# A change to a kernel

A Trainium2 kernel in Tile. Each change is traced through the code before it is run; then its result is given, and at the end why.

## The inputs

From the reference program:

~~~python
D_MODEL = 1024
BATCH = 1
SEQ = 2048
DEPTH = 1
GRID_W = 64
NA_W = D_MODEL // 2
NA_HEAD_DIM = 64
NA_HEADS = NA_W // NA_HEAD_DIM
NA_KH = 8
NA_KW = 16
ML_W = D_MODEL // 2
ML_HEADS = 4
ML_HEAD_DIM = ML_W // ML_HEADS
MIX_W = NA_W + ML_W
ML_CHUNK = 64
CONV_W = 5
EPS = 1e-6
IN_SPLITS = (NA_W,) * 4 + (ML_W,) * 5 + (ML_HEADS,) * 4
IN_W = 4 * NA_W + 5 * ML_W + 4 * ML_HEADS
HEAD_DIM = 64
MIX_WIDTH = D_MODEL
FOURIER_WIDTH = MIX_WIDTH // 2
ATTN_WIDTH = MIX_WIDTH - FOURIER_WIDTH
N_FOURIER_GROUPS = FOURIER_WIDTH // HEAD_DIM
N_SLOTS = ATTN_WIDTH // HEAD_DIM
DILATED_CONFIGS = ((128, 1), (512, 4), (2048, 16))
N_CFG = len(DILATED_CONFIGS)
N_ATTN_HEADS = N_SLOTS * N_CFG
QKV_WIDTH = N_ATTN_HEADS * HEAD_DIM
IN_WIDTH = 2 * FOURIER_WIDTH + 3 * QKV_WIDTH + ATTN_WIDTH
SPLIT_POINTS = tuple(int(p) for p in np.cumsum([FOURIER_WIDTH, FOURIER_WIDTH, QKV_WIDTH, QKV_WIDTH, QKV_WIDTH]))
NORM_EPS = 1e-6
MASK_VALUE = -1e30
_drawn_inputs = setup_inputs
def setup_inputs(seed=0):
    out = dict(first_inputs(seed))
    for name, value in second_inputs(seed + 1).items():
        if name != "x":
            out[name + "_2"] = value
    return out
def setup_inputs(seed=0):
    import zlib
    import numpy as np
    out = dict(_drawn_inputs(seed))
    spreads = {}
    factors = {'b_ada': 3.652,
     'norm_w': 2.731,
     'conv_b': 8.0,
     'rpb': 8.0,
     'ml_norm_w': 3.635,
     'norm_w_2': 6.355,
     'q_norm_w_2': 8.0,
     'k_norm_w_2': 8.0}
    for name, (base, spread) in spreads.items():
        noise = np.random.default_rng([zlib.crc32(name.encode()), seed]).standard_normal(out[name].shape)
        drawn = base * np.exp(spread * noise) if base else spread * noise
        out[name] = __import__('jax').numpy.asarray(drawn.astype(out[name].dtype))
    for name, factor in factors.items():
        out[name] = (out[name] * factor).astype(out[name].dtype)
    return out
~~~

## The kernel

This version passes the check below. Parts that the changes do not touch are left out, as marked.

~~~python
from contextlib import ExitStack
import numpy as np
import concourse.bass as bass
import concourse.tile as tile
from concourse import bass_isa, mybir
from concourse._compat import with_exitstack
F32 = mybir.dt.float32
F16 = mybir.dt.float16
BF = mybir.dt.bfloat16
I32 = mybir.dt.int32
AF = mybir.ActivationFunctionType
OP = mybir.AluOpType
AX = mybir.AxisListType
PSUM = bass.MemoryType.PSUM
T = 2048
D = 1024
NT = T // 128
KT = D // 128
EPS = 1e-6
# ... lines 20 to 24 left out
def merge(*streams):
    streams = [list(x) for x in streams if x]
    total = [sum(c for c, _ in x) or 1.0 for x in streams]
    done = [0.0] * len(streams)
    pos = [0] * len(streams)
    out = []
    while True:
        best = None
        for i, x in enumerate(streams):
            if pos[i] < len(x):
                f = (done[i] + 0.5 * x[pos[i]][0]) / total[i]
                if best is None or f < best[0]:
                    best = (f, i)
        if best is None:
            return out
        i = best[1]
        out.append(streams[i][pos[i]])
        done[i] += streams[i][pos[i]][0]
        pos[i] += 1
# ... lines 44 to 51 left out
class Arena:
# ... lines 53 to 55 left out
    def take(self, want, top=False):
        n = -(-want // 32) * 32
        fit = [i for i, (o, m) in enumerate(self.free) if m >= n]
        if not fit:
            raise MemoryError(f"{n} words, free {self.free}")
        i = fit[-1 if top else 0]
        o, m = self.free[i]
        if m == n:
            self.free.pop(i)
        else:
            self.free[i] = (o, m - n) if top else (o + n, m - n)
        return Buf(self, o + m - n if top else o, n, want)
# ... lines 68 to 81 left out
    def done(self):
        self.a.give(self.o, self.n)
class Ring:
    def __init__(self, arena, n, words):
        self.all = arena.take(n * words)
        o = self.all.o
        self.b = [Buf(arena, o + i * words, words) for i in range(n)]
        self.i = -1
    def next(self):
        self.i += 1
        return self.b[self.i % len(self.b)]
    def done(self):
        self.all.done()
@with_exitstack
def tile_kernel(ctx: ExitStack, tc: tile.TileContext, A, out):
    nc = tc.nc
    pe, act, dve, pool, sp = nc.tensor, nc.scalar, nc.vector, nc.gpsimd, nc.sync
    big = ctx.enter_context(tc.tile_pool(name="big", bufs=1))
    sm = ctx.enter_context(tc.tile_pool(name="sm", bufs=4))
    dram = ctx.enter_context(tc.tile_pool(name="dram", bufs=1, space=bass.MemoryType.DRAM))
# ... lines 102 to 108 stand in the diff
        if name in DBG:
            return DBG[name]
        return dram.tile(shape, dt, name=name)
    vh_d = dbuf("vh_d", [T, 1024], F16)
    o_na = dbuf("o_na", [T, 512])
    y_d = dbuf("y_d", [T, D])
# ... lines 115 to 117 left out
    ub_d = dbuf("ub_d", [8, T])
    gate_d = dbuf("gate_d", [1, D])
    x2_d = dbuf("x2_d", [T, D])
    u_d = dbuf("u_d", [T, 512])
    f_d = dbuf("f_d", [T, 512])
    a_d = [dbuf(f"a_d{c}", [T, 4, 132]) for c in range(3)]
    def pj():
        return ps.tile([128, 512], F32, tag="pj", name="pj", bufs=2)
    def p2():
        return ps.tile([128, 1024], F32, tag="s", name="s", bufs=2)
    def pt():
        return ps.tile([128, 512], F32, tag="pt", name="pt", bufs=2)
    def st():
        return wk.tile([128, 512], F32, tag="st", name="st", bufs=3)
    def sq_dump():
        return st().bitcast(BF)
    def mm(o, l, r, first, last, **k):
        LAST[0] = pe.matmul(o, lhsT=l, rhs=r, start=first, stop=last, **k)
    def mark(s):
        MARKS.append((s, LAST[0].ins.name))
    def stt(o, a, s, b, op0, op1, e=None):
        (e or dve).scalar_tensor_tensor(o, a, s, b, op0=op0, op1=op1)
    def tt(o, a, b, op, e=None):
        (e or dve).tensor_tensor(out=o, in0=a, in1=b, op=op)
    def ts(o, a, s1, s2, op0, op1=None, e=None):
        if op1 is None:
            (e or dve).tensor_scalar(o, a, s1, None, op0=op0)
        else:
            (e or dve).tensor_scalar(o, a, s1, s2, op0=op0, op1=op1)
    def bcast(ap, n=128):
        return bass.AP(tensor=ap.tensor, offset=ap.offset, ap=[[0, n]] + [list(p) for p in ap.ap])
    def small(tag, n, bufs=2, dt=F32):
        return sm.tile([128, n], dt, tag=tag, name=tag, bufs=bufs)
    def tiles(ap):
        return ap.rearrange("(t p) c -> p t c", p=128)
    def const(name, shape, src):
        t = big.tile(shape, src.dtype, name=name)
        sp.dma_start(out=t, in_=src)
# ... lines 156 to 177 stand in the diff
        ts(m, am, lo, 1e30, OP.max, OP.min)
        ts(p.bitcast(I32), m.bitcast(I32), 0x7F800000, None, OP.bitwise_and)
        ts(s_out.bitcast(I32), p.bitcast(I32), -1, (254 + up) << 23, OP.mult, OP.add)
        ts(u_out, p, 2.0 ** -up, None, OP.mult)
    class WUnit:
        def __init__(self, src, cols, uh, mult=None, rows=None):
            self.src, self.cols, self.uh, self.mult, self.rows = src, cols, uh, mult, rows
            self.n = sum(n for _, n in cols)
        def load(self):
            self.raw = ar.take(KT * self.n, True)
            self.rv = self.raw.t[:, :KT * self.n].rearrange("p (k n) -> p k n", n=self.n)
            v = self.src.rearrange("(k p) c -> p k c", p=128)
            o = 0
            for c0, n in self.cols:
                sp.dma_start(out=self.rv[:, :, o:o + n], in_=v[:, :, c0:c0 + n])
                o += n
        def prep(self):
            step = min(KT, max(1, 1024 // self.n))
            ch = [(k, min(KT, k + step)) for k in range(0, KT, step)]
            L = []
            def begin():
                self.am = small("am", 8)
            L.append(begin)
            for i, (a, b) in enumerate(ch):
# ... lines 202 to 208 stand in the diff
                    else:
                        dve.tensor_reduce(out=self.am[:, a:b], in_=v, axis=AX.X, op=OP.max,
                                          apply_absolute_value=True)
                L.append(f)
            def scale():
                m, r = small("wm", 1), small("wr", 1)
                n = len(ch)
                if self.rows is not None:
                    n = KT
                    tt(self.am, self.am, self.rows[1], OP.mult)
                dve.tensor_reduce(out=m, in_=self.am[:, :n], axis=AX.X, op=OP.max)
                pool.partition_all_reduce(r, m, 128, bass_isa.ReduceOp.max)
                self.s, self.u, self.c = small("ws", 1, 4), small("wu", 1, 4), small("wc", 1, 8)
                if self.rows is None:
                    self.mx = small("wx", 1, 4)
# ... lines 224 to 253 left out
        def stream(self):
            return [(0.01, self.load), (8.0, lambda: None)] + self.prep()
        def now(self):
            self.load()
            run(self.prep())
        def done(self):
            self.pair.done()
    def run(L):
        for _, f in L:
            f()
    def mm_list(kind, a, w, c0, c1):
# ... lines 265 to 270 left out
        for k in range(KT):
            wh, wl = w.hi[:, k, c0:c1], w.lo[:, k, c0:c1]
            hh, hl = HP[:, 0, k, sl], HP[:, 1, k, sl]
# ... lines 274 to 278 left out
    def group(kind, a, w, evac, c0=0, c1=None, parts=3):
        box = {}
        L = []
        per = 24 // parts
        n = 512 if kind == "ch" else (c1 or w.n) - c0
        for q in range(parts):
            def f(q=q):
                if q == 0:
                    box["p"] = pj()
                o = box["p"][:, :n]
                ops = mm_list(kind, a, w, c0, c1 or w.n)
                for i in range(per * q, per * q + per):
                    mm(o, ops[i][0], ops[i][1], i == 0, i == 23)
                if q == parts - 1:
                    evac(a, box["p"][:, :n])
            L.append((per * (n / 2.4 + 2.5), f))
        return L
    def tok_groups(w, evac, c0=0, c1=None, ts_=range(NT)):
# ... lines 297 to 301 left out
        sp.dma_start_transpose(out=dst, in_=src)
    def put_h(t, hh):
        turn(HP.rearrange("p s k n -> p (s k) n")[:, :, 128 * t:128 * t + 128], hh.rearrange("p s c -> p (s c)"))
# ... lines 305 to 310 left out
        sp.dma_start(out=xt[t], in_=A["x"][t * 128:(t + 1) * 128, :])
# ... lines 312 to 315 left out
    sp.dma_start(out=badb.t[:, :2048], in_=bcast(A["b_ada"][0:2048]))
    sp.dma_start(out=nwb.t[:, :1024], in_=bcast(A["norm_w"]))
    uh1 = big.tile([128, 1], F32, name="uh1")
    W = {}
# ... lines 320 to 339 left out
        act.activation(sq_dump(), xt[t], AF.Square, accum_out=ssq[:, t:t + 1])
        rsqrt(rx[:, t:t + 1], ssq[:, t:t + 1], 1.0 / D, EPS)
    def rows_build(t):
# ... lines 343 to 345 left out
        hh = hhr.next().h.rearrange("p (s c) -> p s c", s=2)
# ... lines 347 to 351 left out
    csil = big.tile([128, 8], F32, name="csil")
    ce = small("ce", 8, 1)
    act.activation(ce, ccol, AF.Exp, scale=-1.0)
# ... lines 355 to 362 left out
        sp.dma_start(out=ad[:, :2048], in_=A["w_ada"][k * 128:(k + 1) * 128, 0:2048])
# ... lines 364 to 381 left out
    act.activation(arow, arow, AF.Copy, scale=s1_)
    act.activation(brow_, brow_, AF.Copy, scale=s1_)
# ... lines 384 to 386 left out
    hhr = Ring(ar, 2, 1024)
# ... lines 388 to 391 left out
        sp.dma_start(out=r, in_=bcast(b_in[col:col + 256]))
        return r
    def v_evac(w, row, dst, c0):
        def f(t, p):
            s = st()[:, :w.n]
            stt(s, p, w.c, row, OP.mult, OP.add)
            sp.dma_start(out=dst[t * 128:(t + 1) * 128, c0:c0 + w.n], in_=s)
        return f
    LN = 14 * float(np.log(2.0))
    class Na:
# ... lines 402 to 425 left out
        def project(self, g):
            L = []
            for i in range(2):
                def evac(g, p, i=i):
                    s = st()
                    act.activation(s, p, AF.Identity, scale=self.c[:, i:i + 1], bias=self.b[:, i:i + 1])
                    d = (self.q, self.k)[i].h.rearrange("p (s t) -> p s t", s=2)
                    sl = slice(512 * g, 512 * g + 512)
                    dve.tensor_copy(out=d[:, 0, sl], in_=s)
                    tt(d[:, 1, sl], s, d[:, 0, sl], OP.subtract)
                L += group("ch", g, W["qk", self.p], evac, 128 * i, 128 * i + 128)
            return L
        def load(self):
# ... lines 439 to 460 left out
        def steps(self):
            S = {}
# ... lines 463 to 469 left out
            def a(i):
                R0, n, inner, c = geo(i)
                sp_ = [p2(), p2()]
                for x, y in ((0, 0), (0, 1), (1, 0)):
                    for n0, n1 in ((0, 512), (512, n)):
                        if n1 <= n0:
                            continue
                        for h in range(2):
                            hs = slice(64 * h, 64 * h + 64)
                            mm(sp_[h][:, n0:n1], q[hs, x, 128 * i:128 * i + 128],
                               kk[hs, y, 64 * R0 + n0:64 * R0 + n1], x + y == 0, x == 1)
                for h in range(2):
                    sc, nm, sm_ = scr.next().t, small("nm", 2, 6), small("sme", 1, 8)
                    b = self.bt[h].t
                    bb = b[:, 1024:1600] if inner else b[:, 64 * c:64 * c + 512]
                    dve.tensor_tensor_reduce(out=sc[:, :n], in0=sp_[h][:, :n], in1=bb, op0=OP.add, op1=OP.min,
                                             accum_out=nm[:, 0:1], scale=self.nu, scalar=3e38)
# ... lines 487 to 493 stand in the diff
                    S[i, h] = (PT, sm_)
            def c(h):
                def f(i):
                    R0, n, inner, cc = geo(i)
                    PT, sm_ = S.pop((i, h))
                    o = pt()
                    nt = -(-n // 128)
                    for t in range(nt):
                        kp = min(128, n - 128 * t)
                        for x, y in ((0, 0), (0, 1), (1, 0)):
                            mm(o[:, 0:64], PT[0:kp, 5 * x + t, :], self.V4[0:kp, R0 // 2 + t, h, y],
                               t + x + y == 0, t == nt - 1 and x == 1)
                    rs = small("rs", 1, 4)
                    dve.reciprocal(rs, sm_)
                    if h == 0:
                        S["o", i] = wk.tile([128, 134], F32, tag="o2", name="os", bufs=4)
# ... lines 510 to 516 left out
        def done(self):
            for s in [self.q, self.k, self.v] + self.bt:
                s.done()
# ... lines 520 to 522 left out
    sp.dma_start(out=rv, in_=bcast(b_in[1024:1536]))
# ... lines 524 to 534 left out
        sp.dma_start(out=vh_d[t * 128:(t + 1) * 128, :].rearrange("p (h s d) -> p h s d", h=8, s=2), in_=o)
# ... lines 536 to 541 left out
    for t in range(NT):
        def nxt(t=t):
# ... lines 544 to 560 left out
    scr, phr, ptr = Ring(ar, 4, 576), Ring(ar, 3, 640), Ring(ar, 4, 640)
# ... lines 562 to 564 left out
    def gate_groups():
# ... lines 566 to 569 left out
        def evac(t, p):
            stt(G[:, 16 * t:16 * t + 16], p, W["g"].c, grow, OP.mult, OP.add)
# ... lines 572 to 575 left out
    def mv_groups(i):
        box = {}
        def evac(t, p):
            if "r" not in box:
                box["r"] = v_evac(W["mv", i], brow(3072 + 256 * i), v_ml, 256 * i)
            box["r"](t, p)
        return tok_groups(W["mv", i], evac) + [(1.0, W["mv", i].done)]
    for p in range(4):
        if p < 3:
            fill = [(1.0, na[p + 1].pre)]
            for g in range(4):
                fill += na[p + 1].project(g)
            fill += [(1.0, W["qk", p + 1].done)]
            if p < 2:
                nx = W["qk", p + 2].stream()
            else:
                nx = W["mv", 0].stream()
# ... lines 593 to 599 stand in the diff
            W["qk", 0].done()
        na[p].done()
    mark("ml0")
    for b_ in (scr, phr, ptr):
        b_.done()
    scr, ptr = Ring(ar, 4, 516), Ring(ar, 2, 512)
    gsl = ar.take(1200)
    ubr, cnb = Ring(ar, 2, 512), ar.take(516)
    G = gsl.t[:, 0:288]
    COL = gsl.t[:, 288:800].rearrange("p (q n h d) -> p q n h d", q=4, n=NT, h=4)
# ... lines 610 to 612 left out
    class Ml:
        def __init__(self, h):
            self.h = h
        def project(self):
# ... lines 617 to 630 left out
            for i in range(2):
                def evac(g, p, i=i):
                    act.activation(self.qk[i].t[:, 2 + 512 * g:514 + 512 * g], p, AF.Identity, scale=w.c,
                                   bias=bmqk[:, 4 * i + h:4 * i + h + 1])
# ... lines 635 to 651 left out
        def tr(self):
# ... lines 653 to 659 left out
            def f(g):
                p = pt()
                for j in range(4):
                    c0 = 128 * (4 * g + j)
                    pe.transpose(p[:, 128 * j:128 * j + 128], self.qk[1].t[:, c0:c0 + 128], ident)
                act.activation(self.kt.t[:, 512 * g:512 * g + 512], p, AF.Copy, scale=128.0 ** -0.5)
# ... lines 666 to 668 left out
        def steps(self):
# ... lines 670 to 672 left out
            S = {}
# ... lines 674 to 679 left out
            def a(n):
# ... lines 681 to 687 left out
                for d in range(2):
                    c0 = 128 * ch[d]
# ... lines 690 to 707 left out
            def b(n):
# ... lines 709 to 711 left out
                X = buf[:, 256:514].rearrange("p (d e) -> p d e", d=2)
                cur = box.get("cn")
                new = cnb.t[:, 258 * (n % 2):258 * (n % 2) + 258].rearrange("p (d e) -> p d e", d=2)
                for d in range(2):
                    c0 = 128 * ch[d]
# ... lines 717 to 873 left out
    def gate_tanh(key, col0, dst, full):
        def one(i):
            box = {}
            w = W[key, i]
            def evac(t, p):
                if "r" not in box:
                    box["r"] = brow(col0 + 256 * i)
                z = st()
                stt(z[:, 0:256], p, w.c, box["r"], OP.mult, OP.add)
                act.activation(z[:, 256:512], z[:, 0:256], AF.Tanh, scale=0.5)
                o = z[:, 256:512]
                if full:
                    stt(z[:, 0:256], o, 1.0, z[:, 0:256], OP.add, OP.mult)
                    o = z[:, 0:256]
                sp.dma_start(out=dst[128 * t:128 * t + 128, 256 * i:256 * i + 256], in_=o)
            return tok_groups(w, evac) + [(1.0, w.done)]
        return one
    def na_gate(i):
        box = {}
        w = W["nz", i]
        def evac(t, p):
            if t == 0:
                box["r"] = brow(1536 + 256 * i)
            sl = slice(128 * t, 128 * t + 128)
            z, o = st(), rows2.next().t
            sp.dma_start(out=o, in_=o_na[sl, 256 * i:256 * i + 256])
            stt(z[:, 0:256], p, w.c, box["r"], OP.mult, OP.add)
            act.activation(z[:, 256:512], z[:, 0:256], AF.Tanh, scale=0.5)
            stt(z[:, 0:256], z[:, 256:512], 1.0, z[:, 0:256], OP.add, OP.mult)
            stt(o, z[:, 0:256], 0.5, o, OP.mult, OP.mult)
            sp.dma_start(out=y_d[sl, 256 * i:256 * i + 256], in_=o)
        return tok_groups(w, evac) + [(1.0, w.done)]
# ... lines 906 to 908 left out
    run(gate_groups() + [(1.0, W["g"].done)])
    run(merge(ml[0].project(), gate_rows(), W["o", 0].stream()))
    mark("ml")
    run(merge(og(0), ml[0].tr(), W["o", 1].stream()))
    plan = [
        merge(og(1), W["mq", 1].stream()) + merge(ml[1].project(), W["z", 0].stream()),
# ... lines 915 to 921 stand in the diff
        others = [plan[h]]
        if h:
            run(ml[h].tr())
            others.append(ml[h - 1].post())
        run(merge(ml[h].steps(), *others))
# ... lines 927 to 953 stand in the diff
    stt(nw2a, nw2, -1.0, nw2, OP.mult, OP.max)
    def unit2(cols):
        return WUnit(w2, cols, UH2, rows=(nw2, nw2a))
    class Mix:
# ... lines 958 to 963 stand in the diff
            pow2(am, s, u, 14)
            yy = self.yy.next().h.rearrange("p (s c) -> p s c", s=2)
            act.activation(yy[:, 0], y, AF.Copy, scale=s)
# ... lines 967 to 984 stand in the diff
    fnb = ar.take(1024)
    fnr = fnb.t
    sp.dma_start(out=fnr, in_=bcast(A["final_norm_w"]))
    mark("p10")
    xr, yr = Ring(ar, 5, 1024), Ring(ar, 2, 1024)
    yyr, ytr, hhr = Ring(ar, 1, 1024), Ring(ar, 2, 1024), Ring(ar, 1, 1024)
    mix = Mix(wo, yyr, ytr)
    X = {}
    def res(ap, e):
        return ap[128 * e:128 * e + 128]
    def o_loady(t):
        y = yr.next().t[:, :1024]
        sp.dma_start(out=y, in_=res(y_d, t))
        X[t] = y
    def o_split(t):
        mix.split(t, X.pop(t))
# ... lines 1001 to 1023 stand in the diff
        sp.dma_start(out=res(u_d, t), in_=s)
    def u_group(t):
# ... lines 1026 to 1033 stand in the diff
        r.done()
    mark("four")
    qk4r, ops, ub0 = Ring(ar, 1, 1024), Ring(ar, 1, 1280), ar.take(7936)
    scr, phr, ptr = Ring(ar, 3, 512), Ring(ar, 2, 512), Ring(ar, 3, 512)
    uw = []
    for i in range(12):
        c, p = divmod(i, 4)
        o = 512 * c + 128 * p
        uw.append(unit2([(1024 + o, 128), (2560 + o, 128), (4096 + o, 128)]))
    uw[0].load()
    KS, VS = 2.0 ** 11, 2.0 ** -20
    C1, C2, C3 = (float(np.cos(2 * np.pi * j / 16)) for j in (1, 2, 3))
    ftb = ar.take(2944)
    sp.dma_start(out=ftb.t, in_=A["ftab"])
# ... lines 1048 to 1051 left out
    ABs = ar.take(1024)
# ... lines 1053 to 1055 left out
    ab = ar.take(512)
    cs_t = ab.t[:, 0:256]
    sp.dma_start(out=cs_t, in_=A["dft64"])
    wf = ab.t[:, 256:512].rearrange("p (t d) -> p t d", d=64)
    sp.dma_start(out=wf, in_=A["w_fourier_2"].rearrange("(t p) d -> p t d", p=128))
    for ct in range(4):
        p = pt()
        mm(p[:, 0:64], cs_t[:, 0:128], wf[:, ct], True, True)
        mm(p[:, 64:128], cs_t[:, 128:256], wf[:, ct], True, True)
        for g in range(2):
            gs_ = slice(64 * g, 64 * g + 64)
            dve.tensor_copy(out=AA[gs_, ct, 64 * g:64 * g + 64], in_=p[gs_, 0:64])
            ts(BB[gs_, ct, 64 * g:64 * g + 64], p[gs_, 64:128], -1.0, None, OP.mult)
    ab.done()
    run(uw[0].prep())
    psx.close()
    ps = psx.enter_context(tc.tile_pool(name="ps2", bufs=1, space=PSUM))
    def p1():
        return ps.tile([128, 512], F32, tag="s1", name="s1", bufs=4)
    class Four:
        def __init__(self, ct):
            self.ct = ct
        def steps(self):
            ct = self.ct
            Ls = []
            B = {}
            def blk(x, j0, j1=None):
                return x[:, 128 * j0:128 * (j0 + 1 if j1 is None else j1)]
            def load():
                self.U = ar.take(2048)
                B["U"] = self.U.t
                sp.dma_start(out=self.U.t.rearrange("p (t c) -> p t c", t=NT),
                             in_=tiles(u_d)[:, :, 128 * ct:128 * ct + 128])
            Ls.append((1, load))
            def s1():
                self.G = ar.take(2048)
                B["G"] = self.G.t
                U, G_ = B["U"], B["G"]
# ... lines 1094 to 1096 left out
            def s2():
                U, G_ = B["U"], B["G"]
                tt(blk(U, 0, 4), blk(G_, 0, 4), blk(G_, 4, 8), OP.add)
                tt(blk(U, 4, 8), blk(G_, 0, 4), blk(G_, 4, 8), OP.subtract)
                tt(blk(G_, 12, 14), blk(U, 0, 2), blk(U, 2, 4), OP.add)
                tt(blk(G_, 4), blk(U, 0), blk(U, 2), OP.subtract)
                tt(blk(G_, 0), blk(G_, 12), blk(G_, 13), OP.add)
                tt(blk(G_, 8), blk(G_, 12), blk(G_, 13), OP.subtract)
                tt(blk(G_, 12), blk(U, 1), blk(U, 3), OP.subtract)
                tt(blk(U, 0), blk(U, 5), blk(U, 7), OP.subtract)
                tt(blk(U, 1), blk(U, 5), blk(U, 7), OP.add)
                stt(blk(G_, 2), blk(U, 0), C2, blk(U, 4), OP.mult, OP.add)
                stt(blk(G_, 6), blk(U, 0), -C2, blk(U, 4), OP.mult, OP.add)
                stt(blk(G_, 10), blk(U, 1), C2, blk(U, 6), OP.mult, OP.add)
                stt(blk(G_, 14), blk(U, 1), C2, blk(U, 6), OP.mult, OP.subtract)
            Ls.append((2000, s2))
            def s3():
# ... lines 1114 to 1120 stand in the diff
                stt(e, p2_, C2, b0, OP.mult, OP.add)
                stt(f, p2_, -C2, b0, OP.mult, OP.add)
                ts(g, p3_, C3, None, OP.mult)
# ... lines 1124 to 1126 left out
                tt(blk(G_, 1), e, g, OP.add)
                tt(blk(G_, 7), e, g, OP.subtract)
                tt(blk(G_, 3), f, h, OP.add)
                tt(blk(G_, 5), f, h, OP.subtract)
            Ls.append((2000, s3))
            def s3b():
                U, G_ = B["U"], B["G"]
                q1, q2, q3 = (blk(U, j) for j in range(3, 6))
                b4 = blk(U, 12)
# ... lines 1136 to 1148 left out
            def s4(k1):
                G_ = B["G"]
# ... lines 1151 to 1178 left out
            def s5(g):
                p = pt()
                for i in range(4):
                    c0 = 512 * g + 128 * i
# ... lines 1183 to 1195 left out
    class Dil:
# ... lines 1197 to 1202 left out
        def project(self):
            w = uw[self.i]
            Ls = []
            S = {}
            r, nb, L = self.r, self.nb, self.L
            nk = 128 if nb == 1 else 512
            def pre():
# ... lines 1210 to 1235 left out
                S["qr"] = qr
            Ls.append((1.0, pre))
            def evac(n, t, p):
                j = n % 4
                if j == 0:
                    S["qk"] = qk4r.next().t[:, :1024].rearrange("p (j c) -> p j c", j=4)
                    S["ss"] = small("ss16", 16)
                act.activation(S["qk"][:, j], p[:, 0:256], AF.Copy, scale=w.c)
                sq = st()[:, 0:256]
                act.activation(sq, p[:, 0:256], AF.Square, scale=w.c)
                v = p[:, 256:384].rearrange("p (h d) -> p h d", h=2)
                hi, lo = self.V4[:, n, :, 0], self.V4[:, n, :, 1]
                act.activation(hi, v, AF.Copy, scale=VS)
                stt(lo, v, VS, hi, OP.mult, OP.subtract)
                dve.tensor_reduce(out=S["ss"][:, 4 * j:4 * j + 4], in_=sq.rearrange("p (h d) -> p h d", d=64),
                                  axis=AX.X, op=OP.add)
                if j == 3:
                    rr = small("rr16", 16)
                    rsqrt(rr, S["ss"], 1.0 / 64, EPS)
                    kc = rr.rearrange("p (j x) -> p j x", x=4)[:, :, 2:4]
                    ts(kc, kc, KS, None, OP.mult)
                    split(n // 4, S["qk"], rr)
            def split(c, qk, rr):
                h16 = qk.rearrange("p j (h d) -> p (j h) d", d=64)
                tt(h16, h16, rr[:, :, None].to_broadcast([128, 16, 64]), OP.mult)
                q, k = qk[:, :, 0:128], qk[:, :, 128:256]
                tt(q, q, S["qr"][:, None, :].to_broadcast([128, 4, 128]), OP.mult)
                o = ops.next().h
                oq = o[:, 0:1024].rearrange("p (h j x d) -> p j h x d", h=2, j=4, x=2)
                ok = o[:, 1024:2560].rearrange("p (j x d) -> p j x d", j=4, d=64)
                q, k = (x.rearrange("p j (h d) -> p j h d", d=64) for x in (q, k))
                for h in range(2):
                    act.activation(oq[:, :, h, h], q[:, :, h], AF.Copy)
                    tt(oq[:, :, h, 1 - h], q[:, :, h], oq[:, :, h, h], OP.subtract)
                act.activation(ok[:, :, 0:4:2], k, AF.Copy)
                act.activation(ok[:, :, 1:4:2], k, AF.Copy)
                tt(ok[:, :, 4:6], k, ok[:, :, 0:4:2], OP.subtract)
                e, n0 = divmod(512 * c, L)
                q0 = e * self.Lq + self.Lq - L + n0
                for h in range(2):
                    if r == 16:
                        d = self.Q[:, h, 512 * c:512 * c + 512]
                    else:
                        d = self.Q[:, h, q0:q0 + 512]
                    turn(d.rearrange("p (j n) -> p j n", j=4), o[:, 512 * h:512 * h + 512])
                turn(self.K[:, 4 * c:4 * c + 4].rearrange("p t x n -> p (t x) n"), o[:, 1024:2560])
                if nb > 1 and n0 + 512 == L:
                    q0 = e * self.Lq
                    pool.tensor_copy(out=self.Q[:, :, q0:q0 + 64], in_=self.Q[:, :, q0 + L:q0 + L + 64])
            for e in range(r):
                for n in range(nb):
                    Ls += group("tok", (e + 128 * r * n, r), w, lambda t, p, n=e * nb + n: evac(n, t, p))
            Ls.append((1.0, w.done))
            return Ls
        def steps(self):
            r, L, nb = self.r, self.L, self.nb
            nw = 1 if nb == 1 else 2
            W_ = 128 * nw
            items = [(e, i) for e in range(r) for i in range(nb)]
            S = {}
            bs = self.b[:, :(128 if nb == 1 else 512)]
            def key_tiles(e, i):
                if nb == 1:
                    return [e]
                return [e * nb, e * nb + nb - 1] if i == 0 else [e * nb + i - 1, e * nb + i]
            def span(it, x, hs=slice(0, 128)):
                a = key_tiles(*it)
                if len(a) == 1:
                    return self.K[hs, a[0], x, :]
                return self.K[hs, a[0]:a[1] + 1:a[1] - a[0], x, :]
            def query(it, h, hs=slice(0, 128)):
                q0 = it[0] * self.Lq + 128 * it[1]
                return self.Q[hs, h, q0:q0 + 128]
            def a(it):
                s = [p1(), p1()]
                o = wk.tile([128, 134], F32, tag="o2", name="o2", bufs=4)
                P = scr.next().t
                for h in range(2):
                    sv = s[h][:, 0:W_]
                    if nw == 2:
                        sv = sv.rearrange("p (t n) -> p t n", t=2)
                    mm(sv, query(it, h), span(it, h), True, False)
                    hs = slice(64 * h, 64 * h + 64)
                    mm(sv, query(it, h, hs), span(it, 2, hs), False, True)
                var = 256 if nb > 1 and it[1] == 0 else 0
                for h in range(2):
                    co = W_ * h
                    dve.tensor_tensor_reduce(out=P[:, co:co + W_], in0=s[h][:, 0:W_], in1=bs[:, var:var + W_],
                                             op0=OP.add, op1=OP.min, accum_out=o[:, 130 + h:131 + h],
                                             scale=self.un[:, h:h + 1], scalar=3e38)
                ts(o[:, 132:134], o[:, 130:132], LN, None, OP.add)
                for h in range(2):
                    co = W_ * h
                    act.activation(P[:, co:co + W_], P[:, co:co + W_], AF.Exp, scale=-1.0,
# ... lines 1330 to 1336 stand in the diff
            def c(it):
                e, i = it
                PT, o = S.pop(it)
                p = pt()
                kt = key_tiles(*it)
                for h in range(2):
                    ov = p[:, 64 * h:64 * h + 64]
                    for j, t in enumerate(kt):
                        for x, y in ((0, 0), (0, 1), (1, 0)):
                            mm(ov, PT[:, x, h, j], self.V4[:, t, h, y], j + x + y == 0, j == nw - 1 and x == 1)
                act.activation(o[:, 0:128], p[:, 0:128], AF.Copy, scale=self.vu)
                dst = a_d[self.c].rearrange("(l e) u c -> e l u c", e=r)[e, :, self.p, :]
                if nb == 1:
                    sp.dma_start(out=dst, in_=o[:, 0:132])
# ... lines 1351 to 1356 left out
        def done(self):
            self.S.done()
# ... lines 1359 to 1388 left out
    def gf(i):
        cs = slice(256 * i, 256 * i + 256)
        def load(t):
            G2[t] = ffr.next().t
            sp.dma_start(out=G2[t], in_=f_d[128 * t:128 * t + 128, cs])
        def evac(t, p):
            s = G2.pop(t)
            z = silu2(wgf[i], p)
            stt(s, z, 0.5, s, OP.mult, OP.mult)
            sp.dma_start(out=y_d[128 * t:128 * t + 128, cs], in_=s)
# ... lines 1399 to 1416 left out
    mix = Mix(wo2, yyr, ytr)
# ... lines 1418 to 1424 left out
        sp.dma_start(out=y[:, 0:512], in_=y_d[sl, 0:512])
        sp.dma_start(out=x, in_=x2_d[sl, :])
        X[t] = (x, y)
        A3[t] = a3
    def f_merge(t):
        a3 = A3[t]
        nm, ss = a3[:, :, :, 130:132], a3[:, :, :, 128:130]
        M = sm.tile([128, 4, 2], F32, tag="M", name="M", bufs=2)
        w = sm.tile([128, 3, 4, 2], F32, tag="mw", name="mw", bufs=2)
        d = sm.tile([128, 3, 4, 2], F32, tag="md", name="md", bufs=2)
        tt(M, nm[:, 0], nm[:, 1], OP.min)
        tt(M, M, nm[:, 2], OP.min)
        tt(w, M[:, None].to_broadcast([128, 3, 4, 2]), nm, OP.subtract)
        act.activation(w, w, AF.Exp)
        tt(d, w, ss, OP.mult)
        tt(M, d[:, 0], d[:, 1], OP.add)
        tt(M, M, d[:, 2], OP.add)
        dve.reciprocal(M, M)
        ts(M, M, 0.5, None, OP.mult)
# ... lines 1444 to 1450 stand in the diff
    def ga_group(t):
        for i in range(2):
            def evac(t, p, i=i):
                z = silu2(wga[i], p)
                o0 = A3[t][:, 0, 2 * i:2 * i + 2, 0:128]
                tt(X[t][1][:, 512 + 256 * i:768 + 256 * i].rearrange("p (u c) -> p u c", u=2),
                   z.rearrange("p (u c) -> p u c", u=2), o0, OP.mult)
            run(group("tok", t, wga[i], evac))
    def f_split(t):
        mix.split(t, X[t][1])
    def f_out(t):
        x, y = X.pop(t)
        sp.dma_start(out=out[128 * t:128 * t + 128, :], in_=x)
    f_load(0)
    run(pipeline(list(range(NT)), [
# ... lines 1466 to 1468 left out
def _tables():
# ... lines 1470 to 1506 left out
    ss = np.block([[np.sin(th), z], [z, np.sin(th)]]) * nrm
# ... lines 1508 to 1542 left out
~~~

## The check

Each version is built for the chip and then run in the instruction-level simulator with its race detector on. The run must end, and the outputs must be finite and agree with the reference within bounds. A version can fail by a data race, a semaphore race, a deadlock, NaN or inf, wrong values, a read of memory that it has not written, or a refusal by the build. The simulator fills memory that was never written with NaN and refuses most reads of bytes that still belong to an earlier tile. Tile gives a tile its slot at its first write; tiles of one tag take their slots in the order in which the code first writes them, while other ready work may be reordered; a deadlock over slots is found when the kernel is built.

## Change 1, to the kernel above

~~~diff
--- before.py
+++ after.py
@@ -102,7 +102,7 @@
     wk = ctx.enter_context(tc.tile_pool(name="wk", bufs=2))
     psx = ctx.enter_context(ExitStack())
     ps = psx.enter_context(tc.tile_pool(name="ps1", bufs=1, space=PSUM))
-    AW = 32128
+    AW = 32064
     ar = Arena(big.tile([128, AW], F32, name="arena"), AW)
     HP = big.tile([128, 2, KT, T], F16, name="hp")
     def dbuf(name, shape, dt=F32):
@@ -156,22 +156,28 @@
         return t
     def col8(name, src):
         return const(name, [128, src.shape[0] // 128], src.rearrange("(j p) -> p j", p=128))
-    def rsqrt(dst, var, scale, eps, e=None):
-        e = e or dve
+    RC = 0.0703125 * 0.375
+    def rsqrt(dst, var, scale, eps):
         n = dst.shape[-1]
         v, a, b = (small(f"r{x}{n}", n) for x in "vab")
         i = small(f"ri{n}", n, 2, I32)
-        ts(v, var, scale, eps, OP.mult, OP.add)
+        if isinstance(eps, float):
+            ts(v, var, scale * RC * RC, eps * RC * RC, OP.mult, OP.add)
+        else:
+            stt(v, var, scale * RC * RC, eps, OP.mult, OP.add)
         ts(i, v.bitcast(I32), 1, None, OP.logical_shift_right)
-        ts(i, i, -1, 0x5F3759DF, OP.mult, OP.add)
-        cur = i.bitcast(F32)
-        for it in range(3):
-            nxt = dst if it == 2 else b
-            tt(a, cur, cur, OP.mult, e)
-            tt(a, a, v, OP.mult, e)
-            ts(a, a, -0.5, 1.5, OP.mult, OP.add, e)
-            tt(nxt, a, cur, OP.mult, e)
-            cur = nxt
+        ts(i, i, -1, 0x5F3759DF - (1 << 31), OP.mult, OP.add)
+        y = i.bitcast(F32)
+        for z, c, d in ((a, -10.0 / 3, 5.0), (dst, None, -64.0 / 3)):
+            if n == 1:
+                stt(b, y, v, y, OP.mult, OP.mult)
+            else:
+                tt(b, y, y, OP.mult)
+                tt(b, b, v, OP.mult)
+            if c is not None:
+                stt(b, b, c, b, OP.add, OP.mult)
+            stt(z, b, d, y, OP.add, OP.mult)
+            y = z
     def pow2(am, s_out, u_out, up, lo=1e-30):
         n = am.shape[-1]
         m, p = small(f"pw{n}", n, 4), small(f"pp{n}", n, 4)
@@ -202,7 +208,7 @@
                 def f(i=i, a=a, b=b):
                     v = self.rv[:, a:b]
                     if self.mult is not None:
-                        tt(v, v, self.mult()[:, None, :].to_broadcast([128, b - a, self.n]), OP.mult)
+                        tt(v, v, self.mult()[:, None, :].to_broadcast([128, b - a, self.n]), OP.mult, pool)
                     if self.rows is None:
                         dve.tensor_reduce(out=self.am[:, i:i + 1], in_=v, axis=AX.XY, op=OP.max,
                                           apply_absolute_value=True)
@@ -487,7 +493,7 @@
                     ts(nm[:, 1:2], nm[:, 0:1], LN, None, OP.add)
                     act.activation(sc[:, :n], sc[:, :n], AF.Exp, scale=-1.0, bias=nm[:, 1:2], accum_out=sm_)
                     Q = phr.next().h.rearrange("p (s n) -> p s n", s=2)
-                    dve.tensor_copy(out=Q[:, 0, :n], in_=sc[:, :n])
+                    act.activation(Q[:, 0, :n], sc[:, :n], AF.Copy)
                     tt(Q[:, 1, :n], sc[:, :n], Q[:, 0, :n], OP.subtract)
                     PT = ptr.next().h.rearrange("p (x n) -> p x n", n=128)
                     turn(PT, Q.rearrange("p s n -> p (s n)"))
@@ -593,7 +599,26 @@
             run(merge(na[p].steps(), merge(fill, nx) + na[p + 1].load()))
         else:
             rows_ = Ring(ar, 2, 256)
-            fill = merge(mv_groups(0), W["mv", 1].stream())
+            gate_b = ar.take(1024)
+            gate = gate_b.t
+            sp.dma_start(out=gate, in_=bcast(A["b_ada"][2048:3072]))
+            def gate_half(i):
+                gs = [ar.take(512) for _ in range(KT)]
+                def load():
+                    for k, g_ in enumerate(gs):
+                        c0 = 2048 + 512 * i
+                        sp.dma_start(out=g_.t, in_=A["w_ada"][128 * k:128 * k + 128, c0:c0 + 512])
+                def mul():
+                    p_ = pj()
+                    for k, g_ in enumerate(gs):
+                        mm(p_, csil[:, k:k + 1].to_broadcast([128, 128]), g_.t, k == 0, k == KT - 1)
+                        g_.done()
+                    tt(gate[:, 512 * i:512 * i + 512], gate[:, 512 * i:512 * i + 512], p_, OP.add)
+                return [(1.0, load), (7000.0, mul)]
+            gl = [gate_half(i) for i in range(2)]
+            wo = [WUnit(A["w_out"], [(256 * i, 256)], None, lambda i=i: gate[:, 256 * i:256 * i + 256])
+                  for i in range(4)]
+            fill = merge(mv_groups(0), W["mv", 1].stream(), gl[0] + gl[1])
             fill += merge(mv_groups(1), W["g"].stream() + W["mq", 0].stream())
             run(merge(na[p].steps(), fill))
         if p == 0:
@@ -915,7 +940,7 @@
         merge(zg(0), W["z", 1].stream()) + merge(zg(1), W["mq", 2].stream())
         + merge(ml[2].project(), W["mq", 3].stream()),
         merge(ml[3].project(), W["nz", 0].stream()),
-        merge(na_gate(0), W["nz", 1].stream()) + na_gate(1),
+        merge(na_gate(0), W["nz", 1].stream()) + merge(na_gate(1), wo[0].stream() + wo[1].stream()),
     ]
     rows2 = Ring(ar, 2, 256)
     for h in range(4):
@@ -927,27 +952,8 @@
     for b in (gsl, ubr, cnb, scr, ptr, rows_, rows2):
         b.done()
     mark("p10prep")
-    gs = [ar.take(2048) for _ in range(4)]
-    for i, s in enumerate(gs):
-        sp.dma_start(out=s.t.rearrange("p (k c) -> p k c", k=2),
-                     in_=A["w_ada"][256 * i:256 * i + 256, 2048:3072].rearrange("(k p) c -> p k c", p=128))
-    gp = p2()
-    for half in range(2):
-        for k in range(KT):
-            c0 = (k % 2) * 1024 + 512 * half
-            mm(gp[:, 512 * half:512 * half + 512], csil[:, k:k + 1].to_broadcast([128, 128]),
-               gs[k // 2].t[:, c0:c0 + 512], k == 0, k == KT - 1)
-    gate_b = ar.take(1024)
-    gate = gate_b.t
-    sp.dma_start(out=gate, in_=bcast(A["b_ada"][2048:3072]))
-    tt(gate, gate, gp, OP.add)
-    for s in gs:
-        s.done()
-    wo = [WUnit(A["w_out"], [(512 * i, 512)], None, lambda i=i: gate[:, 512 * i:512 * i + 512]) for i in range(2)]
-    wo[0].load()
     run(ml[3].post())
-    run(wo[0].prep())
-    wo[1].now()
+    run(wo[2].stream() + wo[3].stream())
     gate_b.done()
     UH2 = 2.0 ** -9
     nw2a = big.tile([128, 8], F32, name="nw2a")
@@ -958,6 +964,9 @@
         def __init__(self, ws, yy, yt):
             self.ws, self.yy, self.yt = ws, yy, yt
             self.S = {}
+            self.wc = small("mixc", len(ws), 1)
+            for i, w in enumerate(ws):
+                dve.tensor_copy(out=self.wc[:, i:i + 1], in_=w.c)
         def split(self, t, y):
             am, s, u = small("yam", 1), small("ys", 1, 3), small("yu", 1, 4)
             dve.tensor_reduce(out=am, in_=y, axis=AX.X, op=OP.max, apply_absolute_value=True)
@@ -967,18 +976,22 @@
             stt(yy[:, 1], y, s, yy[:, 0], OP.mult, OP.subtract)
             yt = self.yt.next().h.rearrange("p (s k n) -> p s k n", s=2, k=KT)
             turn(yt.rearrange("p s k n -> p (s k) n"), yy.rearrange("p s c -> p (s c)"))
-            self.S[t] = (yt, u)
-        def mul(self, t, i, x):
-            yt, u = self.S[t]
-            w = self.ws[i]
+            c = small("yc", len(self.ws), 4)
+            ts(c, self.wc, u, None, OP.mult)
+            self.S[t] = (yt, c)
+        def mul(self, t, j, x):
+            yt, c = self.S[t]
+            n = self.ws[0].n
             p = pj()
-            for k in range(KT):
-                mm(p, yt[:, 0, k, :], w.hi[:, k, :], k == 0, False)
-                mm(p, yt[:, 0, k, :], w.lo[:, k, :], False, False)
-                mm(p, yt[:, 1, k, :], w.hi[:, k, :], False, k == KT - 1)
-            c = small("yc", 1, 4)
-            tt(c, u, w.c, OP.mult)
-            stt(x[:, 512 * i:512 * i + 512], p, c, x[:, 512 * i:512 * i + 512], OP.mult, OP.add)
+            for i in range(512 * j // n, 512 * (j + 1) // n):
+                w = self.ws[i]
+                o = p[:, n * i - 512 * j:n * (i + 1) - 512 * j]
+                for k in range(KT):
+                    mm(o, yt[:, 0, k, :], w.hi[:, k, :], k == 0, False)
+                    mm(o, yt[:, 0, k, :], w.lo[:, k, :], False, False)
+                    mm(o, yt[:, 1, k, :], w.hi[:, k, :], False, k == KT - 1)
+                xs = x[:, n * i:n * (i + 1)]
+                stt(xs, o, c[:, i:i + 1], xs, OP.mult, OP.add)
     w2 = A["w_in_2"]
     wu = unit2([(0, 512)])
     wu.now()
@@ -1001,23 +1014,27 @@
     def o_loadx(t):
         X[t] = xr.next().t[:, :1024]
         sp.dma_start(out=X[t], in_=res(A["x"], t))
+    eps2 = big.tile([128, 2], F32, name="eps2")
+    dve.memset(eps2[:, 0:1], EPS * RC * RC)
+    dve.memset(eps2[:, 1:2], EPS * RC * RC * UH2 * UH2)
     def o_norm(t):
-        x = X[t]
-        s1, r1 = small("s1", 1), small("r1", 1)
-        act.activation(sq_dump(), x, AF.Square, accum_out=s1)
-        rsqrt(r1, s1, 1.0 / D, EPS, dve)
-        stt(x, x, r1, fnr, OP.mult, OP.mult)
-        sp.dma_start(out=res(x2_d, t), in_=x)
-    def o_h(t):
-        x = X.pop(t)
-        s2, r2 = small("s2", 1), small("r2", 1)
-        act.activation(sq_dump(), x, AF.Square, accum_out=s2)
-        rsqrt(r2, s2, 1.0 / D, EPS, dve)
-        ts(r2, r2, 1.0 / UH2, None, OP.mult)
-        hh = hhr.next().h.rearrange("p (s c) -> p s c", s=2)
-        act.activation(hh[:, 0], x, AF.Copy, scale=r2)
-        stt(hh[:, 1], x, r2, hh[:, 0], OP.mult, OP.subtract)
-        put_h(t, hh)
+        s, r = small("s12", 2), small("r12", 2)
+        if t in (0, NT):
+            dve.memset(s, 1.0)
+        if t < NT:
+            act.activation(sq_dump(), X[t], AF.Square, accum_out=s[:, 0:1])
+        if t:
+            act.activation(sq_dump(), X[t - 1], AF.Square, scale=UH2, accum_out=s[:, 1:2])
+        rsqrt(r, s, 1.0 / D, eps2)
+        if t < NT:
+            stt(X[t], X[t], r[:, 0:1], fnr, OP.mult, OP.mult)
+            sp.dma_start(out=res(x2_d, t), in_=X[t])
+        if t:
+            x = X.pop(t - 1)
+            hh = hhr.next().h.rearrange("p (s c) -> p s c", s=2)
+            act.activation(hh[:, 0], x, AF.Copy, scale=r[:, 1:2])
+            stt(hh[:, 1], x, r[:, 1:2], hh[:, 0], OP.mult, OP.subtract)
+            put_h(t - 1, hh)
     def u_evac(t, p):
         s = st()
         act.activation(s, p, AF.Copy, scale=wu.c)
@@ -1026,8 +1043,8 @@
         run(group("tok", t, wu, u_evac))
     run(pipeline(list(range(NT)), [
         (0, 1, o_loady), (2, 1, o_loadx), (1, 1, o_split), (5, 1, u_group),
-        (2, 1, lambda t: mix.mul(t, 0, X[t])), (2, 1, lambda t: mix.mul(t, 1, X[t])),
-        (3, 1, o_h), (2, 1, o_norm)]))
+        (2, 1, lambda t: mix.mul(t, 0, X[t])), (2, 1, lambda t: mix.mul(t, 1, X[t])), (2, 1, o_norm),
+        (3, 1, lambda t: o_norm(NT) if t == NT - 1 else None)]))
     for w in wo + [wu]:
         w.done()
     for r in (xr, yr, yyr, ytr, hhr, fnb):
@@ -1114,7 +1131,7 @@
                 U, G_ = B["U"], B["G"]
                 for n in range(1, 4):
                     tt(blk(U, n - 1), blk(U, 8 + n), blk(U, 16 - n), OP.subtract)
-                    tt(blk(U, n + 2), blk(U, 8 + n), blk(U, 16 - n), OP.add)
+                    tt(blk(U, n + 2), blk(U, 8 + n), blk(U, 16 - n), OP.add, pool)
                 p1_, p2_, p3_ = (blk(U, j) for j in range(3))
                 b0, b4 = blk(U, 8), blk(U, 12)
                 e, f, g, h = (blk(U, j) for j in (9, 10, 11, 13))
@@ -1330,7 +1347,7 @@
                                    bias=o[:, 132 + h:133 + h], accum_out=o[:, 128 + h:129 + h])
                 Q = phr.next().h[:, :4 * W_].rearrange("p (s n) -> p s n", s=2)
                 dve.tensor_copy(out=Q[:, 0], in_=P[:, :2 * W_])
-                tt(Q[:, 1], P[:, :2 * W_], Q[:, 0], OP.subtract)
+                tt(Q[:, 1], P[:, :2 * W_], Q[:, 0], OP.subtract, pool)
                 PT = ptr.next().h[:, :4 * W_].rearrange("p (x n) -> p x n", n=128)
                 turn(PT, Q.rearrange("p s n -> p (s n)"))
                 S[it] = (PT.rearrange("p (s h j) n -> p s h j n", s=2, h=2), o)
@@ -1444,7 +1461,7 @@
         tt(w, w, M[:, None].to_broadcast([128, 3, 4, 2]), OP.mult)
         for c in range(3):
             o = a3[:, c, :, 0:128].rearrange("p u (h d) -> p u h d", h=2)
-            tt(o, o, w[:, c, :, :, None].to_broadcast([128, 4, 2, 64]), OP.mult)
+            tt(o, o, w[:, c, :, :, None].to_broadcast([128, 4, 2, 64]), OP.mult, dve if c == 0 else pool)
         o0 = a3[:, 0, :, 0:128]
         tt(o0, o0, a3[:, 1, :, 0:128], OP.add)
         tt(o0, o0, a3[:, 2, :, 0:128], OP.add)
~~~

### Trace

1. The hunks, in order.
 - `AW` drops from 32128 to 32064 words.
 - `rsqrt` is rewritten: `RC`, a negative seed, two polynomial stages, `eps` as float or tile, no `e` argument. It touches tags `rv{n}`, `ra{n}`, `rb{n}`, `ri{n}`.
 - The `mult` multiply of `WUnit.prep` goes to pool.
 - In Na `steps`, the fp16 copy goes to act.
 - The gate computation moves into the fill for p == 3: 16 arena pieces of 512 words, `pj()`, and `wo` as four units of 256 columns.
 - `plan[3]` gains `wo[0]` and `wo[1]`. The old gate block goes, and `wo[2]`, `wo[3]` follow `ml[3].post()`.
 - `Mix` gains `self.wc` (tag `mixc`), a wider `yc`, and `mul` with sub-groups in one bank.
 - `o_norm` and `o_h` merge, using `eps2`, `s12`, `r12`; the pipeline list changes.
 - Pool takes one add in `s3`, one subtract in Dil, and the multiplies for c = 1, 2 in `f_merge`.

2. `AW`. The arena loses 64 words, 256 bytes per partition. `take` raises MemoryError only if no hole fits. The peak depends on rings and units whose lines are left out, so no total can be formed.

3. `rsqrt`, seed. RC = 0.0703125 * 0.375 = 0.0263671875 = 27/1024. Write V for `var*scale + eps`. The first line then gives v = V * RC * RC. The shift gives i = bits(v) >> 1. The next line gives -i + 0x5F3759DF - 2^31, near -1e9 and inside int32. The fp32 ALU rounds this by at most tens of units, which is harmless in a seed. Relative to the usual seed, the subtraction of 2^31 flips the sign bit, so y0 is about -1/sqrt(v). Is a negative seed a fault? Not alone: the last stage can turn the sign back.

4. `rsqrt`, first stage, c = -10/3, d = 5. b = y*y*v = w, close to 1. Then b = (w - 10/3)*w, and a = (b + 5)*y. At w = 1 this is (1 - 3.3333 + 5)*y = 2.6667*y. The third-order step is (15 - 10w + 3w²)/8, and the code's polynomial is 8/3 of it. So a = (8/3)*y1, with y1 = -1/sqrt(v) to good accuracy.

5. `rsqrt`, second stage, c None, d = -64/3. b = a*a*v = 64/9 = 7.1111. dst = (7.1111 - 21.3333)*a = -14.2222 * 2.6667 * y1 = -37.926*y1 = +37.926/sqrt(v). The sign is right. The factor is 1024/27, exactly 1/RC.

6. Does the prescale cancel it? sqrt(v) = RC*sqrt(V), so 1/sqrt(v) = 37.926/sqrt(V). Hence dst = 37.926 * 37.926 / sqrt(V) = about 1438/sqrt(V). Cancelling needs v = V/(RC*RC); the code multiplies by RC*RC instead. Test at V = 1: v = 0.000695, 1/sqrt(v) = 37.93, a = -101.1, b = 10229*0.000695 = 7.11, dst = (7.11 - 21.33)*(-101.1) = 1438. The right value is 1. The result is wrong on every call, for n == 1 and for wider n alike.

7. Could `eps2` or a caller compensate? `eps2` holds `EPS * RC * RC` and `EPS * RC * RC * UH2 * UH2`, the same prescale, so column 0 has the same 1438. The visible float callers, `rsqrt(rx[:, t:t + 1], ssq[:, t:t + 1], 1.0 / D, EPS)` and the one writing `rr`, apply no correction in the printed lines.

8. Where does this factor first hurt? In `o_norm`, column 1 sums (UH2*x)², so the right r is 512/rms(x). The code gives 512*1438 = 736,000/rms(x). `act.activation(hh[:, 0], x, AF.Copy, scale=r[:, 1:2])` writes fp16, whose largest finite value is 65504. Any element with |x| above 0.09 rms exceeds it, which is most of every row. The overscaled first norm does not help, because this second norm is independent of x's scale. The fp16 value becomes inf, `hh[:, 1]` then holds finite minus inf, and `u_group` multiplies both by weights of mixed sign: inf plus -inf is NaN. The earlier norm for layer 1 uses the same `rsqrt` for `rx`; its split into `hh` is in lines left out, so whether it overflows there is not known.

9. Pool multiplies. `v` and `self.mult()` are SBUF, as are `blk(U, ...)`, `P`, `Q` and `a3`. The Trainium skill's PSUM page bars GpSimd only from PSUM, and none of these operands is there. Each ordering comes from Tile's dependency tracking. Nothing fails here.

10. Gate. `load` issues the eight DMAs of a half before `mul` reads them. The matmuls cover k = 0 to 7 with start at 0 and stop at 7 into one 512-column bank. `tt(gate..., p_, OP.add)` runs on dve, with one PSUM input. `gate` was filled by the DMA of `b_ada[2048:3072]`. `wo[0]` is first multiplied in `plan[3]`, long after both halves. `csil` is a `big` tile, live throughout. Closed.

11. `Mix.mul`. For j = 0, n = 256: i = 0 and 1, o = p[:, 0:256] and p[:, 256:512]. The second group's start clears the written-bits of the whole bank, as the PSUM page says, but not the data. The first group's 24 matmuls have all finished accumulating by program order, so its sums survive. Reads of the first half beside writes of the second share a bank and are serialised by Tile. For j = 1, i = 2 and 3. `c` is [128, 4], from `wc` copied out of each `w.c`. Sound.

12. `o_norm` schedule. At t = 0 the memset fills column 1 before `rsqrt` reads it; at a middle trip, t = 7, both columns come from activations; at NT both are 1.0 first and column 1 is overwritten. `X.pop(t - 1)` at NT takes tile 15. Every byte is written before it is read.

13. Weighing. The slots, banks and reads traced show no fault, while arena space stays unformed. The reciprocal root is wrong by 1438 on every schedule, and at the printed scale of 512 it pushes fp16 beyond its range. The expected failure is inf and then NaN; finite wrong values would be the alternative if the conversion saturated.

Verdict before the run: it produces NaN or inf (chance of passing: 4 in 100).

### Result

The version produced NaN or inf.

~~~text
NonfiniteError: arena_69 has 115213 nonfinite elements, 87.90054321289063%
~~~

## Trying a fix

Step 6 found it: `rsqrt` returns 1024/27 squared times too much. In `arena_69`, 115213 of likely 131072 elements are nonfinite, 87.9%, fitting step 8's fp16 overflow; which norm hit first is not shown. `RC` must be 1024/27; its definition also mends both `eps2` columns.

~~~diff
--- before.py
+++ after.py
@@ -157,5 +157,5 @@
     def col8(name, src):
         return const(name, [128, src.shape[0] // 128], src.rearrange("(j p) -> p j", p=128))
-    RC = 0.0703125 * 0.375
+    RC = 1.0 / (0.0703125 * 0.375)
     def rsqrt(dst, var, scale, eps):
         n = dst.shape[-1]
~~~

With `RC` = 1024/27, v = 1438*V, so the stages' factor 1024/27 over sqrt(v) gives 1/sqrt(V), for float `eps` and for `eps2` alike. The larger v is far inside fp32 range. The seed's few percent of error falls to about 1e-4, then near 1e-8. No space or order changes. The remaining risk is a second fault, in the moved gate or the pool work, that the nonfinite stop hid. Chance of passing: 90 in 100.

The patched version passed the check.

The pass confirms that `RC` was the fault. The one line cures the fault, adds no order and gives up no part of the change. The moved gate and the pool work passed only with the rest, none tested alone, and the patched version was not run on a chip.

## Why change 1 failed

An iteration whose stages are not normalised must have their leftover factor cancelled, by a prescale or by a scale of the result. With stages that return C/sqrt(v) and no scale of the result, v has to be C²·V; this follows from the two polynomials in `rsqrt`, where C is the inverse of the printed `RC`. Before the change each round used -0.5 and 1.5, which leave a correct root unchanged, and no prescale existed. A chip would compute the same wrong factor, so it would be harmed; not run.

The trace in hindsight. Steps 3 to 8 decided it, and their arithmetic holds. The message settles the doubt left in step 13 between nonfinite values and finite wrong ones. Step 8 left the layer 1 split open because its lines are left out, and neither the message nor the pass closes that; so its answer that the factor first hurts in `o_norm` is not shown. Step 2 left the arena total open; the build reached the simulator, so space sufficed, and the patched version needs no more.

To carry over. When a rewritten iteration carries unnormalised coefficients, evaluate it at one input such as V = 1 and check that the prescale, or a scale of the result, cancels the leftover factor rather than squaring it. Then follow the excess to the first narrow format, here fp16.
